# A change to a kernel

A Trainium2 kernel in Tile for eight cores. Each change is traced through the code before it is run; then its result is given, and at the end why.

## The inputs

From the reference program:

~~~python
D_MODEL = 1024
BATCH = 1
SEQ = 512
DEPTH = 1
PLE_DIM = 256
N_HEADS = 8
HEAD_DIM = 64
N_KV_HEADS = 2
HEADS_PER_GROUP = N_HEADS // N_KV_HEADS
L_CMP = 32
D_STRIDE = 16
CMP_HIDDEN = 256
L_SLC = 64
N_SEL = 16
WINDOW = 512
Q_BLOCK = 128
N_BUCKETS = 32
MAX_EXACT = N_BUCKETS // 2
MAX_DISTANCE = 128
D_CONV = D_MODEL // 2
CONV_WIDTH = 31
D_FF = 2816
FFN_CONV_WIDTH = 3
EPS = 1e-6
NEG = -1e30
FORCE = 1e4
N_CONV_IN = 2 * D_CONV
N_Q = N_HEADS * HEAD_DIM
N_KV = 6 * N_KV_HEADS * HEAD_DIM
N_NSA_GATE = 3 * N_HEADS
N_MERGE = 2 * D_MODEL
N_IN = N_CONV_IN + N_Q + N_KV + N_NSA_GATE + N_MERGE
kernel_name = "hybrid_conformer_nsa_gated_block"
_first_inputs = setup_float32
_narrow_inputs = setup_float32
~~~

## The kernel

This version passes the check below. Parts that the changes do not touch are left out, as marked.

~~~python
import numpy as np
import ml_dtypes
from concourse import mybir
import concourse.bass as bass
BF = mybir.dt.bfloat16
F32 = mybir.dt.float32
FR = mybir.dt.float32r
ALU = mybir.AluOpType
ACTF = mybir.ActivationFunctionType
AX = mybir.AxisListType
GROUPS = [list(range(8))]
W8 = ("core_a", "core_b", "hbm")
W4 = ("core_b", "hbm")
EPS = 1e-6
# ... lines 15 to 41 left out
def kernel(tc, ins, outs):
# ... lines 43 to 50 left out
    c_hot = nc.inline_tensor(_bias_onehot().astype(bf))
# ... lines 52 to 55 left out
    MULT, ADD, SUB, MAX, POW = ALU.mult, ALU.add, ALU.subtract, ALU.max, ALU.pow
    V, A, P, T, S = nc.vector, nc.scalar, nc.gpsimd, nc.tensor, nc.sync
    def stt(out, in0, s, in1, op0, op1, eng=None, **kw):
        return (eng or V).scalar_tensor_tensor(out=out, in0=in0, scalar=s, in1=in1, op0=op0, op1=op1, **kw)
    def ts(out, in0, s1, s2=None, op0=MULT, op1=None, eng=None):
        if s2 is None:
            return (eng or V).tensor_scalar(out=out, in0=in0, scalar1=s1, scalar2=None, op0=op0)
        else:
            return (eng or V).tensor_scalar(out=out, in0=in0, scalar1=s1, scalar2=s2, op0=op0, op1=op1)
    def tt(out, in0, in1, op, eng=None):
        return (eng or V).tensor_tensor(out=out, in0=in0, in1=in1, op=op)
    with tc.sbuf_pool(name="sb", bufs=1) as pool, \
            tc.tile_pool(name="ps", bufs=1, space=bass.MemoryType.PSUM) as psp, \
            tc.tile_pool(name="dr", bufs=1, space=bass.MemoryType.DRAM) as drp:
        def sb(shape, dt, name, tag=None):
            return pool.tile(shape, dt, name=name, tag=tag or name)
        def pg(shape, dt, name):
            return psp.tile(shape, dt, name=name, tag="g", bufs=7)
        wps = psp.tile([128, 512], F32, name="wps", tag="w", bufs=1)
        def warm(lhs, rhs, n):
            for _ in range(n):
                T.matmul(wps[0:lhs.shape[1], 0:rhs.shape[1]], lhs, rhs, start=True, stop=True)
        def gate(dma, inst):
            tc.add_manual_dep(dma.ins, inst.ins.name, mybir.DependencyInfo(mybir.DependencyClass.Sync, mybir.DependencyReason.DATA), reason="pace bulk loads")
        def exchange(pairs, pattern, stream=None):
            with tc.collective(replica_groups=GROUPS, shared_outs=[d for d, _ in pairs], sems=1, stream=stream) as cc:
                (recv,) = cc.sems
                n = 0
                for d, s in pairs:
                    kw = {"repeat": pattern} if "S" not in pattern.split("->")[0] else {"rearrange": pattern}
                    n += cc.remote_dma_broadcast_einops(d, s, remote_sem=recv, **kw)
                cc.wait_inc(recv, n, acquire=[d for d, _ in pairs])
        mats = sb([128, 320], BF, "mats")
        eye = mats[:, 0:128]
        eye2 = mats[:, 128:192]
        xr = sb([128, 4, 1024], BF, "xr")
        st1 = sb([8, 128], BF, "st1")
        st2 = sb([34, 64], BF, "st2")
        brow = sb([1, 64], BF, "brow")
        st3 = sb([32, 2, 64], BF, "st3")
        st4 = sb([8, 384], BF, "st4")
# ... lines 97 to 112 stand in the diff
        wi = ins["w_in"][0].rearrange("(k p) c -> p k c", p=128)
        zp_cm = tc.sbuf_pool(name="zp", bufs=1)
        zp = zp_cm.__enter__()
        def zt(shape, dt, name, tag=None):
            return zp.tile(shape, dt, name=name, tag=tag or name)
        r_kk = zt([128, 8, 2, 64], BF, "r_kk")
        r_q = zt([128, 8, 64], BF, "r_q")
        r_vg = zt([128, 8, 132], BF, "r_vg")
        r_a = zt([128, 8, 2, 64], BF, "r_a")
        r_u = zt([128, 8, 2, 64], BF, "r_u")
        r_m = zt([128, 8, 256], BF, "r_m")
        r_c1 = zt([128, 32, 64], BF, "r_c1")
        r_c2 = zt([64, 2, 64], BF, "r_c2")
        w_kk = zt([128, 8, 2, 64], FR, "w_kk")
        w_qq = zt([128, 8, 2, 64], FR, "w_qq")
        w_vg = zt([128, 8, 132], FR, "w_vg")
        w_a = zt([128, 8, 2, 64], FR, "w_a")
        w_u = zt([128, 8, 2, 64], FR, "w_u")
        w_m = zt([128, 8, 256], FR, "w_m")
# ... lines 132 to 137 stand in the diff
        for j in range(2):
            S.dma_start(out=r_a[:, :, j, :], in_=wi[:, :, bass.ds(o64 + (1536 + 128 * j), 64)])
        for j in range(2):
            S.dma_start(out=r_vg[:, :, 64 * j:64 * j + 64], in_=wi[:, :, bass.ds(o64 + (1920 + 256 * j), 64)])
# ... lines 142 to 331 stand in the diff
        wao = sb([128, 4, 1024], BF, "wao")
        wout = sb([128, 8, 1024], BF, "wout")
        wpl = sb([128, 2, 1024], BF, "wpl")
        gf = sb([128, 512], BF, "gf")
        gp = sb([128, 512], BF, "gp")
        gl = sb([128, 512], BF, "gl")
# ... lines 338 to 396 stand in the diff
        def bulk(out, in_):
            gate(S.dma_start(out=out, in_=in_), g_bulk)
        for q in range(4):
            bulk(out=wout[:, 2 * q:2 * q + 2, :], in_=ins["w_out"][0].rearrange("(k p) c -> p k c", p=128)[:, 2 * q:2 * q + 2, :])
        for h in range(2):
            bulk(out=xo[64 * h:64 * h + 64, :], in_=x[0, bass.ds(pid * 64, 64), 512 * h:512 * h + 512])
        for nm_, t in (("norm_ffn", gf), ("norm_ple", gp), ("norm_final", gl)):
            src = ins[nm_]
            for h in range(2):
                v = src[0:1, 512 * h:512 * h + 512] if nm_ != "norm_final" else src[512 * h:512 * h + 512].unsqueeze(0)
                bulk(out=t[64 * h:64 * h + 64, :], in_=v.broadcast_to([64, 512]))
        for gv in range(2):
            bulk(out=st4[3 * gv:3 * gv + 3, 0:352], in_=ins["ffn_dw_w"][0][:, bass.ds(pid * 352 + 2816 * gv, 352)])
# ... lines 410 to 480 stand in the diff
        with tc.sbuf_pool(name="fp", bufs=1, reuse_waits="tile") as fp:
            def ft(shape, dt, name, tag=None):
                return fp.tile(shape, dt, name=name, tag=tag or name)
            wup = ft([128, 8, 704], BF, "wup")
            for q in range(2):
                for gv in range(2):
                    gate(S.dma_start(out=wup[:, 4 * q:4 * q + 4, 352 * gv:352 * gv + 352],
                                     in_=ins["w_up"][0].rearrange("(k p) c -> p k c", p=128)[:, 4 * q:4 * q + 4, bass.ds(pid * 352 + 2816 * gv, 352)]), g_up)
            wdn = ft([128, 3, 1024], BF, "wdn")
# ... lines 490 to 504 left out
            def normT(xt, g, name):
# ... lines 506 to 511 left out
                for q in range(2):
                    ps = pg([128, 256], F32, name + "t")
                    for j in range(2):
                        T.matmul(ps[:, 128 * j:128 * j + 128], xg[:, 256 * q + 128 * j:256 * q + 128 * j + 128], dr[:], start=True, stop=True)
# ... lines 516 to 518 left out
                    else:
                        A.copy(o[:].rearrange("p k r -> p (k r)"), ps[:])
                    outs_.append(o)
                return outs_
            kmap = [0, 4, 1, 5, 2, 6, 3, 7]
# ... lines 524 to 530 stand in the diff
            hall = [ft([128, 8, 256], BF, "hall%d" % q) for q in range(2)]
            with tc.collective(replica_groups=GROUPS, shared_outs=[t[:] for t in hall], sems=2) as cc:
                n = [cc.remote_dma_broadcast_einops(hall[q][:], hT[q][:].rearrange("p k r -> p (k r)"), remote_sem=cc.sems[q], repeat="R p f -> S p R f") for q in range(2)]
# ... lines 534 to 540 stand in the diff
                T.transpose(pt[:, t, :], st4[:, 128 * t:128 * t + 128], eye[0:8, 0:8])
            V.tensor_copy(fw[:], pt[:])
            pT = ft([128, 2, 64], BF, "pT")
            pt = pg([128, 2, 64], BF, "ptpl")
            for k in range(2):
                T.transpose(pt[:, k, :], pr[:, 128 * k:128 * k + 128], eye[0:64, 0:64])
            V.tensor_copy(pT[:], pt[:])
            ppl = ft([128, 512], F32, "ppl")
            pq = rowmm(pT, wpl, 2, "pple")
            ts(ppl[:], pq[:], 0.5)
            warm(hT[1][:, 0:2].rearrange("p k r -> p (k r)"), hT[1][:].rearrange("p k r -> p (k r)"), 12)
            act = ft([128, 3, 512], BF, "act")
            res = {}
            def upmm(ps, t, gv, q):
# ... lines 555 to 579 stand in the diff
                gate(S.dma_start(out=wpg[:, 2 * q:2 * q + 2, :], in_=ins["w_ple_gate"][0].rearrange("(k p) c -> p k c", p=128)[:, 2 * q:2 * q + 2, :]), g_dn)
            for t in range(1, 3):
                for gv in range(2):
# ... lines 583 to 611 stand in the diff
                    cc.wait_inc(cc.sems[q], n[q], acquire=[dr_[q][:]])
            x2 = ft([128, 512], F32, "x2")
            xg2 = ft([128, 512], BF, "xg2")
            xnT = []
# ... lines 616 to 622 stand in the diff
                tt(x2[:, c], px2[:], x1[:, c], ADD)
                tt(xg2[:, c], x2[:, c], gp[:, c], MULT)
                ps = pg([128, 256], BF, "ptn")
                for j in range(2):
                    T.transpose(ps[:, 128 * j:128 * j + 128], xg2[:, 256 * q + 128 * j:256 * q + 128 * j + 128], eye)
# ... lines 628 to 630 left out
                else:
                    A.copy(o[:].rearrange("p k r -> p (k r)"), ps[:])
# ... lines 633 to 649 left out
            tt(xgl[:], x3[:], gl[:], MULT)
            fin = [ft([128, 256], BF, "fin%d" % q) for q in range(2)]
            fall = [ft([128, 8, 256], BF, "fall%d" % q, tag="hall%d" % q) for q in range(2)]
            for q in range(2):
                ts(fin[q][:], xgl[:, 256 * q:256 * q + 256], rr[:])
            with tc.collective(replica_groups=GROUPS, shared_outs=[t[:] for t in fall], sems=2) as cc:
                n = [cc.remote_dma_broadcast_einops(fall[q][:], fin[q][:], remote_sem=cc.sems[q], repeat="R p f -> S p R f") for q in range(2)]
                for q in range(2):
                    cc.wait_inc(cc.sems[q], n[q], acquire=[fall[q][:]])
            for q in range(2):
# ... lines 660 to 662 stand in the diff
~~~

## The check

Each version is built for the chip and then run in the instruction-level simulator with its race detector on. The run must end, and the outputs must be finite and agree with the reference within bounds. A version can fail by a data race, a semaphore race, a deadlock, NaN or inf, wrong values, a read of memory that it has not written, or a refusal by the build. The simulator fills memory that was never written with NaN and refuses most reads of bytes that still belong to an earlier tile. Tile gives a tile its slot at its first write; tiles of one tag take their slots in the order in which the code first writes them, while other ready work may be reordered; a deadlock over slots is found when the kernel is built.

## Change 1, to the kernel above

~~~diff
--- before.py
+++ after.py
@@ -97,16 +97,25 @@
         hot = sb([33, 1040], BF, "hot")
         relc = sb([32, 1], BF, "relc")
         gmt = sb([128, 2], F32, "gmt")
+        order = tc.manual_schedule()
+        order.__enter__()
         A.dma_start(out=mats[:], in_=c_mat[:, :])
         A.dma_start(out=st1[:], in_=ins["norm_mix"][0].rearrange("(k p) -> k p", p=128))
+        A.dma_start(out=relc[:], in_=ins["rel_bias"][:, :])
+        A.dma_start(out=hot[:], in_=c_hot[:, :])
         nc.scalar.preload_act_table_set("exp_and_others")
         for i in range(4):
             S.dma_start(out=xr[:, i, :], in_=x[0, 128 * i:128 * i + 128, :])
-        P.dma_start(out=relc[:], in_=ins["rel_bias"][:, :])
-        P.dma_start(out=hot[:], in_=c_hot[:, :])
+        P.dma_start(out=st3[:, 0, :], in_=ins["cmp_pe_k"][0])
+        P.dma_start(out=st3[:, 1, :], in_=ins["cmp_pe_v"][0])
+        P.dma_start(out=st2[0:31, :], in_=ins["conv_dw_w"][0])
+        P.dma_start(out=st2[31:32, :], in_=ins["conv_dw_b"][:, :])
+        P.dma_start(out=st2[32:33, :], in_=ins["conv_ln_g"][:, :])
+        P.dma_start(out=st2[33:34, :], in_=ins["conv_ln_b"][:, :])
+        P.dma_start(out=brow[:], in_=ins["conv_dw_b"][:, :])
         wz = sb([128, 512], BF, "wz")
         V.memset(wz[:], 0.0)
-        warm(wz[:, 0:128], wz[:], 10)
+        warm(wz[:, 0:128], wz[:], 12)
         pid = nc.partition_id()
         gid = pid // 4
         o64 = gid * 64
@@ -132,6 +141,7 @@
         wc1 = zt([128, 32, 64], FR, "wc1")
         wc2 = zt([64, 2, 64], FR, "wc2")
         xT = zt([128, 8, 512], FR, "xT")
+        blk = zt([128, 32, 32], FR, "blk")
         for j in range(2):
             S.dma_start(out=r_kk[:, :, j, :], in_=wi[:, :, bass.ds(o64 + (1792 + 256 * j), 64)])
         S.dma_start(out=r_q[:], in_=wi[:, :, bass.ds(pid * 64 + 1024, 64)])
@@ -142,190 +152,12 @@
         S.dma_start(out=r_vg[:, :, 128:132], in_=wi[:, :, bass.ds(pid * 3 + 2304, 4)])
         for j in range(2):
             S.dma_start(out=r_u[:, :, j, :], in_=wi[:, :, bass.ds(pid * 64 + 512 * j, 64)])
-        P.dma_start(out=st3[:, 0, :], in_=ins["cmp_pe_k"][0])
-        P.dma_start(out=st3[:, 1, :], in_=ins["cmp_pe_v"][0])
-        P.dma_start(out=st2[0:31, :], in_=ins["conv_dw_w"][0])
-        P.dma_start(out=st2[32:33, :], in_=ins["conv_ln_g"][:, :])
-        P.dma_start(out=st2[33:34, :], in_=ins["conv_ln_b"][:, :])
-        P.dma_start(out=st2[31:32, :], in_=ins["conv_dw_b"][:, :])
-        P.dma_start(out=brow[:], in_=ins["conv_dw_b"][:, :])
         S.dma_start(out=r_c1[0:64, :, :], in_=ins["w_ck1"][0].rearrange("(l d) h -> d l h", d=64))
         S.dma_start(out=r_c1[64:128, :, :], in_=ins["w_cv1"][0].rearrange("(l d) h -> d l h", d=64))
         S.dma_start(out=r_c2[:, 0, :], in_=ins["w_ck2"][0])
         S.dma_start(out=r_c2[:, 1, :], in_=ins["w_cv2"][0])
         S.dma_start(out=gmt[:], in_=c_gm[bass.ds(pid, 1), :].broadcast_to([128, 2]))
         S.dma_start(out=r_m[:], in_=wi[:, :, bass.ds(pid * 256 + 2328, 256)])
-        ones = sb([128, 128], FR, "ones")
-        onesf = sb([128, 128], F32, "onesf")
-        V.memset(onesf[:], 1.0)
-        onesb = sb([1, 128], BF, "onesb")
-        V.memset(onesb[:], 1.0)
-        mhalf = sb([128, 4], F32, "mhalf")
-        V.memset(mhalf[:], -0.5)
-        A2 = sb([128, 544], BF, "A2")
-        P.memset(A2[:], 0.0)
-        relb = sb([33, 128], BF, "relb")
-        V.memset(relb[:], -1e30)
-        V.tensor_copy(ones[:], onesf[:])
-        V.tensor_copy(relb[0:32, :], relc[:].to_broadcast([32, 128]))
-        rowv = sb([128, 1040], BF, "rowv", tag="shB")
-        for o, n in ((0, 512), (512, 512), (1024, 16)):
-            ps = pg([128, 512], F32, "pbias")
-            T.matmul(ps[:, 0:n], relb[:], hot[:, o:o + n], start=True, stop=True)
-            V.tensor_copy(rowv[:, o:o + n], ps[:, 0:n])
-        scr = drp.tile([128, 1040], BF, name="scr")
-        P.dma_start(out=scr[:, :], in_=rowv[:])
-        tb = sb([128, 912], BF, "tb")
-        sf = scr[:, :]
-        P.dma_start(out=tb[:], in_=bass.AP(sf.tensor, sf.offset + 127, [[1039, 128], [1, 912]]))
-        gcol = sb([128, 8], F32, "gcol")
-        pt = pg([128, 8], BF, "ptg")
-        T.transpose(pt[:], st1[:], eye[0:8, 0:8])
-        V.tensor_copy(gcol[:], pt[:])
-        ss = sb([128, 4], F32, "ss")
-        junk = sb([128, 1024], BF, "junk", tag="shA")
-        for i in range(4):
-            A.activation(junk[:], xr[:, i, :], ACTF.Square, accum_out=ss[:, i:i + 1])
-        P.tensor_copy(w_kk[:], r_kk[:])
-        for k in range(8):
-            pt = pg([128, 512], BF, "ptx")
-            for i in range(4):
-                T.transpose(pt[:, 128 * i:128 * i + 128], xr[:, i, 128 * k:128 * k + 128], eye)
-            if k in (0, 1, 2, 4, 6):
-                ts(xT[:, k, :], pt[:], gcol[:, k:k + 1])
-            else:
-                A.activation(xT[:, k, :], pt[:], ACTF.Copy, scale=gcol[:, k:k + 1])
-        rst = sb([128, 4], F32, "rst")
-        rsth = sb([128, 4], F32, "rsth")
-        ts(rst[:], ss[:], 1.0 / 1024, EPS, MULT, ADD)
-        tt(rst[:], rst[:], mhalf[:], POW, eng=P)
-        dg = sb([128, 4, 128], FR, "dg")
-        prb = pg([128, 512], F32, "prb")
-        for i in range(4):
-            ts(dg[:, i, :], eye, rst[:, i:i + 1])
-        ts(rsth[:], rst[:], 0.5)
-        for i in range(4):
-            T.matmul(prb[:, 128 * i:128 * i + 128], ones[:], dg[:, i, :], start=True, stop=True)
-        RB = sb([128, 512], F32, "RB")
-        A.copy(RB[:], prb[:])
-        V.tensor_copy(w_qq[:], r_q[:].unsqueeze(2).to_broadcast([128, 8, 2, 64]))
-        P.tensor_copy(w_a[:], r_a[:])
-        P.tensor_copy(w_vg[:], r_vg[:])
-        P.tensor_copy(w_u[:], r_u[:])
-        pt = pg([128, 32], BF, "ptp")
-        T.transpose(pt[:], st3[:].rearrange("l j d -> l (j d)"), eye[0:32, 0:32])
-        pe = sb([128, 32], F32, "pe")
-        V.tensor_copy(pe[:], pt[:])
-        pt = pg([64, 34], BF, "ptc")
-        T.transpose(pt[:], st2[:], eye[0:34, 0:34])
-        cw = sb([128, 34], F32, "cw")
-        V.tensor_copy(cw[0:64, :], pt[:])
-        V.tensor_copy(cw[64:128, :], pt[:])
-        wv = sb([128, 16], BF, "wv")
-        V.memset(wv[:], 0.0)
-        ts(wv[0:64, :], cw[0:64, 0:31:2], 0.5)
-        ts(wv[64:128, 1:16], cw[64:128, 1:31:2], 0.5)
-        lng = sb([128, 2], F32, "lng")
-        ts(lng[:], cw[:, 32:34], 0.5)
-        D = sb([128, 16, 64], BF, "D")
-        tt(D[:], eye2.unsqueeze(1).to_broadcast([128, 16, 64]), wv[:].unsqueeze(2).to_broadcast([128, 16, 64]), MULT, eng=P)
-        P.tensor_copy(wc1[:, 0:16], r_c1[:, 0:16])
-        V.tensor_copy(wc1[:, 16:32], r_c1[:, 16:32])
-        P.tensor_copy(wc2[:], r_c2[:])
-        P.tensor_copy(w_m[:, :, 0:128], r_m[:, :, 0:128])
-        V.tensor_copy(w_m[:, :, 128:256], r_m[:, :, 128:256])
-        def zmm(wk, name):
-            ps = pg([128, 512], F32, name)
-            for k in range(8):
-                T.matmul(ps[:], wk(k), xT[:, k, :], start=k == 0, stop=k == 7)
-            return ps
-        def fl(w):
-            return lambda k: w[:, k].rearrange("p j c -> p (j c)")
-        kk = sb([128, 512], FR, "kk")
-        qq = sb([128, 512], FR, "qq")
-        za = sb([128, 512], FR, "za")
-        uz = sb([128, 512], F32, "uz", tag="shA")
-        tt(kk[:], zmm(fl(w_kk), "zkk")[:], RB[:], MULT)
-        stt(qq[:], zmm(fl(w_qq), "zqq")[:], 0.125, RB[:], MULT, MULT)
-        tt(za[:], zmm(fl(w_a), "zza")[:], RB[:], MULT)
-        vv = sb([128, 4, 128], BF, "vv")
-        gt = sb([128, 4, 4], F32, "gt")
-        for i in range(4):
-            ps = pg([128, 132], F32, "zvg")
-            for k in range(8):
-                T.matmul(ps[:], xT[:, k, 128 * i:128 * i + 128], w_vg[:, k, :], start=k == 0, stop=k == 7)
-            A.activation(vv[:, i, :], ps[:, 0:128], ACTF.Copy, scale=rst[:, i:i + 1])
-            A.activation(gt[:, i, :], ps[:, 128:132], ACTF.Tanh, scale=rsth[:, i:i + 1])
-        ts(gt[:], gt[:], 0.5, 0.5, MULT, ADD)
-        tt(uz[:], zmm(fl(w_u), "zu")[:], RB[:], MULT)
-        tu = sb([64, 512], F32, "tu", tag="shB")
-        A.activation(tu[:], uz[64:128, :], ACTF.Tanh, scale=0.5)
-        stt(A2[0:64, 32:544], tu[:], 1.0, uz[0:64, :], ADD, MULT)
-        stt(A2[64:128, 33:544], tu[:, 0:511], 1.0, uz[0:64, 0:511], ADD, MULT)
-        blk = zt([128, 32, 32], FR, "blk")
-        V.memset(blk[:, :, 31:32].bitcast(F32), 0.0)
-        zav = za[:].rearrange("p (c l) -> p c l", l=16)
-        for q in range(2):
-            tt(blk[:, 16 * q:16 * q + 16, 0:31], zav[:, q:q + 31, :].rearrange("p c l -> p l c"),
-               pe[:, 16 * q:16 * q + 16].unsqueeze(2).to_broadcast([128, 16, 31]), ADD)
-        ph = [pg([64, 32], F32, "ph%d" % j) for j in range(2)]
-        for l in range(32):
-            for j in range(2):
-                T.matmul(ph[j][:], wc1[64 * j:64 * j + 64, l, :], blk[64 * j:64 * j + 64, l, :], start=l == 0, stop=l == 31)
-        hx = sb([64, 2, 32], F32, "hx")
-        for j in range(2):
-            V.tensor_copy(hx[:, j, :], ph[j][:])
-        h2 = sb([64, 2, 32], F32, "h2")
-        tt(h2[:], hx[:], hx[:], MULT)
-        ts(h2[:], h2[:], 0.044715, 1.0, MULT, ADD)
-        tt(h2[:], h2[:], hx[:], MULT)
-        A.activation(h2[:], h2[:], ACTF.Tanh, scale=0.7978845608028654)
-        hg = sb([64, 2, 32], FR, "hg")
-        stt(hg[:], h2[:], 1.0, hx[:], ADD, MULT)
-        pk = pg([64, 96], F32, "pk")
-        T.matmul(pk[:, 0:32], wc2[:, 0, :], hg[:, 0, :], start=True, stop=True)
-        T.matmul(pk[0:32, 32:96], hg[:, 1, :], wc2[:, 1, :], start=True, stop=True)
-        ck = sb([64, 96], FR, "ck")
-        V.memset(ck[:].bitcast(F32), 0.0)
-        V.tensor_copy(ck[:, 0:32], pk[:, 0:32])
-        V.tensor_copy(ck[0:32, 32:96], pk[0:32, 32:96])
-        cka = sb([64, 8, 96], FR, "cka")
-        exchange([(cka[:], ck[:])], "R p f -> S p R f", "ck")
-        PR = [sb([128, 2, 512], BF, "PR%d" % i) for i in range(2)]
-        PTs = [sb([128, 2, 512], BF, "PTs%d" % i) for i in range(2)]
-        oT = sb([64, 512], BF, "oT")
-        nm = sb([128, 4, 2], F32, "nm")
-        sm = sb([128, 4, 2], F32, "sm")
-        rs = sb([128, 4, 2], F32, "rs")
-        dgs = sb([128, 4, 3, 128], BF, "dgs")
-        def scores(i):
-            n = 128 * (i + 1)
-            sp = [pg([128, 512], F32, "sps%d" % b) for b in range(2)]
-            for b in range(2):
-                T.matmul(sp[b][:, 0:n], qq[64 * b:64 * b + 64, 128 * i:128 * i + 128], kk[64 * b:64 * b + 64, 0:n], start=True, stop=False)
-            pr_ = PR[i % 2]
-            for b in range(2):
-                T.matmul(sp[b][:, 0:n], eye, tb[:, 384 - 128 * i:384 - 128 * i + n], start=False, stop=True)
-                V.tensor_reduce(out=nm[:, i, b:b + 1], in_=sp[b][:, 0:n], axis=AX.X, op=MAX, negate=True)
-                A.activation(pr_[:, b, 0:n], sp[b][:, 0:n], ACTF.Exp, bias=nm[:, i, b:b + 1], accum_out=sm[:, i, b:b + 1])
-        def probs(i):
-            n = 128 * (i + 1)
-            V.reciprocal(rs[:, i, :], sm[:, i, :])
-            tt(rs[:, i, :], rs[:, i, :], gt[:, i, 1:3], MULT)
-            pts = PTs[i % 2]
-            for b in range(2):
-                ts(dgs[:, i, b, :], eye, rs[:, i, b:b + 1])
-                ps = pg([128, 512], F32, "pPT")
-                for j in range(i + 1):
-                    T.matmul(ps[:, 128 * j:128 * j + 128], PR[i % 2][:, b, 128 * j:128 * j + 128], dgs[:, i, b, :], start=True, stop=True)
-                if b == 0:
-                    V.tensor_copy(pts[:, b, 0:n], ps[:, 0:n])
-                else:
-                    A.copy(pts[:, b, 0:n], ps[:, 0:n])
-        def values(i, po):
-            for b in range(2):
-                for j in range(i + 1):
-                    T.matmul(po[:, 128 * i:128 * i + 128], vv[:, j, 64 * b:64 * b + 64], PTs[i % 2][:, b, 128 * j:128 * j + 128], start=i == 0 and b == 0 and j == 0, stop=False)
         xo = sb([128, 512], BF, "xo")
         pr = sb([64, 256], BF, "pr")
         wco = sb([128, 4, 1024], BF, "wco")
@@ -338,59 +170,251 @@
         for w, nm_ in ((wco, "w_conv_out"), (wao, "w_attn_out")):
             for q in range(4):
                 S.dma_start(out=w[:, q, :], in_=ins[nm_][0].rearrange("(r g p) c -> g r p c", g=4, p=16)[q])
-        scores(0)
-        scores(1)
-        pcv = pg([128, 4, 64], F32, "pcv")
-        for i in range(4):
-            T.matmul(pcv[:, i, :], onesb[:], brow[:], start=True, stop=False)
-            for m in range(16):
-                T.matmul(pcv[:, i, :], A2[:, 2 + 2 * m + 128 * i:2 + 2 * m + 128 * i + 128], D[:, m, :], start=False, stop=m == 15)
+        ones = sb([128, 128], FR, "ones")
+        onesf = sb([128, 128], F32, "onesf")
+        onesb = sb([1, 128], BF, "onesb")
+        mhalf = sb([128, 4], F32, "mhalf")
+        A2 = sb([128, 544], BF, "A2")
+        relb = sb([33, 128], BF, "relb")
+        rowv = sb([128, 1040], BF, "rowv", tag="shB")
+        scr = drp.tile([128, 1040], BF, name="scr")
+        tb = sb([128, 912], BF, "tb")
+        gcol = sb([128, 8], F32, "gcol")
+        ss = sb([128, 4], F32, "ss")
+        junk = sb([128, 1024], BF, "junk", tag="shA")
+        rst = sb([128, 4], F32, "rst")
+        rsth = sb([128, 4], F32, "rsth")
+        dg = sb([128, 4, 128], FR, "dg")
+        RB = sb([128, 512], F32, "RB")
+        pe = sb([128, 32], F32, "pe")
+        cw = sb([128, 34], F32, "cw")
+        wv = sb([128, 16], BF, "wv")
+        lng = sb([128, 2], F32, "lng")
+        D = sb([128, 16, 64], BF, "D")
+        kk = sb([128, 512], FR, "kk")
+        qq = sb([128, 512], FR, "qq")
+        za = sb([128, 512], FR, "za")
+        vv = sb([128, 4, 128], BF, "vv")
+        gt = sb([128, 4, 4], F32, "gt")
+        hx = sb([64, 2, 32], F32, "hx")
+        h2 = sb([64, 2, 32], F32, "h2")
+        hg = sb([64, 2, 32], FR, "hg")
+        ck = sb([64, 96], FR, "ck")
+        cka = sb([64, 8, 96], FR, "cka")
         stl = sb([128, 8], F32, "stl")
-        sqt = sb([128, 4, 64], F32, "sqt", tag="shC")
-        V.tensor_reduce(out=stl[:, 0:4], in_=pcv[:], axis=AX.X, op=ADD)
-        A.activation(sqt[:], pcv[:], ACTF.Square)
-        V.tensor_reduce(out=stl[:, 4:8], in_=sqt[:], axis=AX.X, op=ADD)
         sta = sb([128, 8, 8], F32, "sta")
-        exchange([(sta[:], stl[:])], "R p f -> S p R f", "st")
-        po = pg([64, 512], F32, "po")
+        gid_e = sb([64, 2, 64], FR, "gid_e")
+        kc = sb([64, 32], FR, "kc")
+        vc = sb([32, 64], BF, "vc")
+        cm = sb([128, 4], F32, "cm")
+        csum = sb([128, 4], F32, "csum")
+        Pc = sb([128, 4, 32], BF, "Pc")
+        rc = sb([128, 4], F32, "rc")
+        cmask = sb([128, 1], F32, "cmask")
+        PcT = sb([32, 4, 128], BF, "PcT")
         mgt = sb([128, 8, 2, 64], BF, "mgt")
+        mga = sb([128, 8, 2, 64], BF, "mga")
+        sred = sb([128, 8], F32, "sred")
+        lv = sb([128, 4], F32, "lv")
+        cn = sb([128, 4, 64], BF, "cn")
+        a3 = sb([64, 512], BF, "a3")
+        a3a = sb([128, 4, 64], BF, "a3a")
+        oa = sb([128, 4, 64], BF, "oa")
+        PR = [sb([128, 2, 512], BF, "PR%d" % i) for i in range(2)]
+        PTs = [sb([128, 2, 512], BF, "PTs%d" % i) for i in range(2)]
+        oT = sb([64, 512], BF, "oT")
+        nm = sb([128, 4, 2], F32, "nm")
+        sm = sb([128, 4, 2], F32, "sm")
+        rs = sb([128, 4, 2], F32, "rs")
+        dgs = sb([128, 4, 3, 128], BF, "dgs")
+        foldr = sb([128, 128], FR, "foldr")
+        V.memset(onesf[:], 1.0)
+        V.memset(onesb[:], 1.0)
+        V.memset(mhalf[:], -0.5)
+        V.memset(relb[:], -1e30)
+        V.memset(wv[:], 0.0)
+        V.memset(blk[:, :, 31:32].bitcast(F32), 0.0)
+        V.memset(ck[:].bitcast(F32), 0.0)
+        V.memset(st4[:, 352:384], 0.0)
+        V.memset(cmask[:], 1.0)
+        V.memset(A2[:], 0.0)
+        V.tensor_copy(ones[:], onesf[:])
+        P.affine_select(out=cmask[:], in_=cmask[:], compare_op=ALU.is_ge, fill=0.0, base=-31, pattern=[[0, 1]], channel_multiplier=1)
+        for i in range(4):
+            A.activation(junk[:], xr[:, i, :], ACTF.Square, accum_out=ss[:, i:i + 1])
+        pt = pg([128, 8], BF, "ptg")
+        T.transpose(pt[:], st1[:], eye[0:8, 0:8])
+        V.tensor_copy(gcol[:], pt[:])
+        V.tensor_copy(foldr[:], mats[:, 192:320])
+        V.tensor_copy(relb[0:32, :], relc[:].to_broadcast([32, 128]))
+        for h in range(2):
+            P.tensor_copy(w_kk[:, 4 * h:4 * h + 4], r_kk[:, 4 * h:4 * h + 4])
+        for k in range(8):
+            pt = pg([128, 512], BF, "ptx")
+            for i in range(4):
+                T.transpose(pt[:, 128 * i:128 * i + 128], xr[:, i, 128 * k:128 * k + 128], eye)
+            if k in (0, 1, 2, 4, 6):
+                ts(xT[:, k, :], pt[:], gcol[:, k:k + 1])
+            else:
+                A.activation(xT[:, k, :], pt[:], ACTF.Copy, scale=gcol[:, k:k + 1])
+            if k == 2:
+                ts(rst[:], ss[:], 1.0 / 1024, EPS, MULT, ADD)
+                tt(rst[:], rst[:], mhalf[:], POW, eng=P)
+        for o, n in ((0, 512), (512, 512), (1024, 16)):
+            ps = pg([128, 512], F32, "pbias")
+            T.matmul(ps[:, 0:n], relb[:], hot[:, o:o + n], start=True, stop=True)
+            A.copy(rowv[:, o:o + n], ps[:, 0:n])
+        V.tensor_copy(w_qq[:], r_q[:].unsqueeze(2).to_broadcast([128, 8, 2, 64]))
+        for i in range(4):
+            ts(dg[:, i, :], eye, rst[:, i:i + 1])
+        ts(rsth[:], rst[:], 0.5)
+        P.tensor_copy(w_a[:], r_a[:])
+        P.dma_start(out=scr[:, :], in_=rowv[:])
+        P.tensor_copy(w_vg[:], r_vg[:])
+        def zmm(wk, name):
+            ps = pg([128, 512], F32, name)
+            for k in range(8):
+                T.matmul(ps[:], wk(k), xT[:, k, :], start=k == 0, stop=k == 7)
+            return ps
+        def fl(w):
+            return lambda k: w[:, k].rearrange("p j c -> p (j c)")
+        zkk = zmm(fl(w_kk), "zkk")
+        pt = pg([64, 34], BF, "ptc")
+        T.transpose(pt[:], st2[:], eye[0:34, 0:34])
+        V.tensor_copy(cw[0:64, :], pt[:])
+        V.tensor_copy(cw[64:128, :], pt[:])
+        ts(wv[0:64, :], cw[0:64, 0:31:2], 0.5)
+        ts(wv[64:128, 1:16], cw[64:128, 1:31:2], 0.5)
+        ts(lng[:], cw[:, 32:34], 0.5)
+        pt = pg([128, 32], BF, "ptp")
+        T.transpose(pt[:], st3[:].rearrange("l j d -> l (j d)"), eye[0:32, 0:32])
+        V.tensor_copy(pe[:], pt[:])
+        sf = scr[:, :]
+        P.dma_start(out=tb[:], in_=bass.AP(sf.tensor, sf.offset + 127, [[1039, 128], [1, 912]]))
+        P.tensor_copy(w_u[:], r_u[:])
+        tt(D[:], eye2.unsqueeze(1).to_broadcast([128, 16, 64]), wv[:].unsqueeze(2).to_broadcast([128, 16, 64]), MULT, eng=P)
+        P.tensor_copy(wc1[:, 0:16], r_c1[:, 0:16])
+        P.tensor_copy(wc2[:], r_c2[:])
+        P.tensor_copy(w_m[:, :, 0:128], r_m[:, :, 0:128])
+        zqq = zmm(fl(w_qq), "zqq")
+        prb = pg([128, 512], F32, "prb")
+        for i in range(4):
+            T.matmul(prb[:, 128 * i:128 * i + 128], ones[:], dg[:, i, :], start=True, stop=True)
+        A.copy(RB[:], prb[:])
+        tt(kk[:], zkk[:], RB[:], MULT)
+        stt(qq[:], zqq[:], 0.125, RB[:], MULT, MULT)
+        tt(za[:], zmm(fl(w_a), "zza")[:], RB[:], MULT)
+        for i in range(4):
+            ps = pg([128, 132], F32, "zvg")
+            for k in range(8):
+                T.matmul(ps[:], xT[:, k, 128 * i:128 * i + 128], w_vg[:, k, :], start=k == 0, stop=k == 7)
+            A.activation(vv[:, i, :], ps[:, 0:128], ACTF.Copy, scale=rst[:, i:i + 1])
+            A.activation(gt[:, i, :], ps[:, 128:132], ACTF.Tanh, scale=rsth[:, i:i + 1])
+        zav = za[:].rearrange("p (c l) -> p c l", l=16)
+        for q in range(2):
+            tt(blk[:, 16 * q:16 * q + 16, 0:31], zav[:, q:q + 31, :].rearrange("p c l -> p l c"),
+               pe[:, 16 * q:16 * q + 16].unsqueeze(2).to_broadcast([128, 16, 31]), ADD)
+        V.tensor_copy(wc1[:, 16:32], r_c1[:, 16:32])
+        ts(gt[:], gt[:], 0.5, 0.5, MULT, ADD)
+        sps = {}
+        def scores(i):
+            n = 128 * (i + 1)
+            sp = [pg([128, 512], F32, "sps%d" % b) for b in range(2)]
+            sps[i] = sp
+            for b in range(2):
+                T.matmul(sp[b][:, 0:n], qq[64 * b:64 * b + 64, 128 * i:128 * i + 128], kk[64 * b:64 * b + 64, 0:n], start=True, stop=False)
+            for b in range(2):
+                T.matmul(sp[b][:, 0:n], eye, tb[:, 384 - 128 * i:384 - 128 * i + n], start=False, stop=True)
+        def softmax(i):
+            n = 128 * (i + 1)
+            for b in range(2):
+                V.tensor_reduce(out=nm[:, i, b:b + 1], in_=sps[i][b][:, 0:n], axis=AX.X, op=MAX, negate=True)
+                A.activation(PR[i % 2][:, b, 0:n], sps[i][b][:, 0:n], ACTF.Exp, bias=nm[:, i, b:b + 1], accum_out=sm[:, i, b:b + 1])
+        def scales(i):
+            V.reciprocal(rs[:, i, :], sm[:, i, :])
+            tt(rs[:, i, :], rs[:, i, :], gt[:, i, 1:3], MULT)
+            for b in range(2):
+                ts(dgs[:, i, b, :], eye, rs[:, i, b:b + 1])
+        def transp(i):
+            n = 128 * (i + 1)
+            pts = PTs[i % 2]
+            for b in range(2):
+                ps = pg([128, 512], F32, "pPT")
+                for j in range(i + 1):
+                    T.matmul(ps[:, 128 * j:128 * j + 128], PR[i % 2][:, b, 128 * j:128 * j + 128], dgs[:, i, b, :], start=True, stop=True)
+                if b == 0:
+                    V.tensor_copy(pts[:, b, 0:n], ps[:, 0:n])
+                else:
+                    A.copy(pts[:, b, 0:n], ps[:, 0:n])
+        def values(i):
+            for b in range(2):
+                for j in range(i + 1):
+                    T.matmul(po[:, 128 * i:128 * i + 128], vv[:, j, 64 * b:64 * b + 64], PTs[i % 2][:, b, 128 * j:128 * j + 128], start=i == 0 and b == 0 and j == 0, stop=False)
         def mergegate(j):
             ps = zmm(lambda k: w_m[:, k, 128 * j:128 * j + 128], "zm%d" % j)
             tmp = sb([128, 512], F32, "mtmp%d" % j, tag="sh" + "CD"[j])
             tt(tmp[:], ps[:], RB[:], MULT)
             A.activation(mgt[:, :, j, :], tmp[:].rearrange("p (s f) -> p s f", s=8), ACTF.Tanh, scale=0.5)
-        probs(0)
+        scores(0)
+        softmax(0)
+        scores(1)
+        softmax(1)
+        uz = sb([128, 512], F32, "uz", tag="shA")
+        tu = sb([64, 512], F32, "tu", tag="shB")
+        tt(uz[:], zmm(fl(w_u), "zu")[:], RB[:], MULT)
+        A.activation(tu[:], uz[64:128, :], ACTF.Tanh, scale=0.5)
+        scales(0)
+        stt(A2[0:64, 32:544], tu[:], 1.0, uz[0:64, :], ADD, MULT)
+        stt(A2[64:128, 33:544], tu[:, 0:511], 1.0, uz[0:64, 0:511], ADD, MULT)
+        ph = [pg([64, 32], F32, "ph%d" % j) for j in range(2)]
+        for l in range(32):
+            for j in range(2):
+                T.matmul(ph[j][:], wc1[64 * j:64 * j + 64, l, :], blk[64 * j:64 * j + 64, l, :], start=l == 0, stop=l == 31)
+        for j in range(2):
+            V.tensor_copy(hx[:, j, :], ph[j][:])
+        tt(h2[:], hx[:], hx[:], MULT)
+        ts(h2[:], h2[:], 0.044715, 1.0, MULT, ADD)
+        tt(h2[:], h2[:], hx[:], MULT)
+        A.activation(h2[:], h2[:], ACTF.Tanh, scale=0.7978845608028654)
+        transp(0)
+        stt(hg[:], h2[:], 1.0, hx[:], ADD, MULT)
+        po = pg([64, 512], F32, "po")
+        values(0)
         scores(2)
-        values(0, po)
-        mergegate(0)
-        probs(1)
+        softmax(2)
+        scales(1)
+        pk = pg([64, 96], F32, "pk")
+        T.matmul(pk[:, 0:32], wc2[:, 0, :], hg[:, 0, :], start=True, stop=True)
+        T.matmul(pk[0:32, 32:96], hg[:, 1, :], wc2[:, 1, :], start=True, stop=True)
+        V.tensor_copy(ck[:, 0:32], pk[:, 0:32])
+        V.tensor_copy(ck[0:32, 32:96], pk[0:32, 32:96])
+        exchange([(cka[:], ck[:])], "R p f -> S p R f", "ck")
+        pcv = pg([128, 4, 64], F32, "pcv")
+        def conv(i):
+            T.matmul(pcv[:, i, :], onesb[:], brow[:], start=True, stop=False)
+            for m in range(16):
+                T.matmul(pcv[:, i, :], A2[:, 2 + 2 * m + 128 * i:2 + 2 * m + 128 * i + 128], D[:, m, :], start=False, stop=m == 15)
+        conv(0)
+        conv(1)
+        transp(1)
+        conv(2)
+        values(1)
+        conv(3)
+        scales(2)
+        sqt = sb([128, 4, 64], F32, "sqt", tag="shC")
+        V.tensor_reduce(out=stl[:, 0:4], in_=pcv[:], axis=AX.X, op=ADD)
+        A.activation(sqt[:], pcv[:], ACTF.Square)
         scores(3)
-        values(1, po)
-        mergegate(1)
-        sred = sb([128, 8], F32, "sred")
-        V.tensor_reduce(out=sred[:], in_=sta[:].rearrange("p r f -> p f r"), axis=AX.X, op=ADD)
-        ts(sred[:], sred[:], 1.0 / 512)
-        lv = sb([128, 4], F32, "lv")
-        tt(lv[:], sred[:, 0:4], sred[:, 0:4], MULT)
-        tt(lv[:], sred[:, 4:8], lv[:], SUB)
-        ts(lv[:], lv[:], EPS, op0=ADD)
-        tt(lv[:], lv[:], mhalf[:], POW, eng=P)
-        cn = sb([128, 4, 64], BF, "cn")
-        pcn = pg([64, 512], BF, "pcn")
-        for i in range(4):
-            ts(cn[:, i, :], pcv[:, i, :], sred[:, i:i + 1], lv[:, i:i + 1], SUB, MULT)
-            T.transpose(pcn[:, 128 * i:128 * i + 128], cn[:, i, :], eye)
-        ld = sb([64, 512], F32, "ld", tag="shA")
-        th = sb([64, 512], F32, "th", tag="shB")
-        ts(ld[:], pcn[:], lng[0:64, 0:1], lng[0:64, 1:2], MULT, ADD)
-        A.activation(th[:], ld[:], ACTF.Tanh)
-        a3 = sb([64, 512], BF, "a3")
-        stt(a3[:], th[:], 1.0, ld[:], ADD, MULT)
-        a3a = sb([128, 4, 64], BF, "a3a")
-        exchange([(a3a[:, g], a3[16 * g:16 * g + 16].rearrange("p (s f) -> p s f", s=8)) for g in range(4)], "R p S f -> S (R p) f", "a3")
-        gid_e = sb([64, 2, 64], FR, "gid_e")
+        V.tensor_reduce(out=stl[:, 4:8], in_=sqt[:], axis=AX.X, op=ADD)
+        exchange([(sta[:], stl[:])], "R p f -> S p R f", "st")
+        softmax(3)
+        V.tensor_copy(w_m[:, :, 128:256], r_m[:, :, 128:256])
         for j in range(2):
             ts(gid_e[:, j, :], eye[0:64, 0:64], gmt[0:64, j:j + 1])
+        mergegate(0)
+        transp(2)
+        values(2)
+        scales(3)
         pk2 = pg([64, 96], F32, "pk2")
         for r in range(8):
             g_bulk = T.matmul(pk2[:], gid_e[:, r // 4, :], cka[:, r, :], start=r == 0, stop=r == 7)
@@ -410,71 +434,73 @@
             bulk(out=st4[6 + gv:7 + gv, 0:352], in_=ins["ffn_dw_b"][:, bass.ds(pid * 352 + 2816 * gv, 352)])
         bulk(out=pr[:], in_=ins["p"][0, 0])
         bulk(out=wpl[:], in_=ins["w_ple"][0].rearrange("(k p) c -> p k c", p=128))
-        kc = sb([64, 32], FR, "kc")
-        vc = sb([32, 64], BF, "vc")
         V.tensor_copy(kc[:], pk2[:, 0:32])
         V.tensor_copy(vc[:], pk2[0:32, 32:96])
+        mergegate(1)
+        exchange([(mga[:].rearrange("p r j f -> p r (j f)"), mgt[:].rearrange("p s j f -> p s (j f)"))], "R p S f -> S p R f", "mg")
         pcb = pg([128, 4, 32], F32, "pcb")
         for i in range(4):
             T.matmul(pcb[:, i, :], qq[0:64, 128 * i:128 * i + 128], kc[:], start=True, stop=False)
             T.matmul(pcb[:, i, :], eye, tb[:, 415 - 128 * i:415 - 128 * i + 497:16], start=False, stop=True)
-        cm = sb([128, 4], F32, "cm")
-        csum = sb([128, 4], F32, "csum")
-        Pc = sb([128, 4, 32], BF, "Pc")
         V.tensor_reduce(out=cm[:], in_=pcb[:], axis=AX.X, op=MAX, negate=True)
         for i in range(4):
             A.activation(Pc[:, i, :], pcb[:, i, :], ACTF.Exp, bias=cm[:, i:i + 1], accum_out=csum[:, i:i + 1])
-        rc = sb([128, 4], F32, "rc")
+        transp(3)
+        V.tensor_reduce(out=sred[:], in_=sta[:].rearrange("p r f -> p f r"), axis=AX.X, op=ADD)
+        ts(sred[:], sred[:], 1.0 / 512)
+        tt(lv[:], sred[:, 0:4], sred[:, 0:4], MULT)
+        tt(lv[:], sred[:, 4:8], lv[:], SUB)
+        ts(lv[:], lv[:], EPS, op0=ADD)
+        tt(lv[:], lv[:], mhalf[:], POW, eng=P)
+        values(3)
         V.reciprocal(rc[:], csum[:])
         tt(rc[:], rc[:], gt[:, :, 0], MULT)
-        cmask = sb([128, 1], F32, "cmask")
-        P.memset(cmask[:], 1.0)
-        P.affine_select(out=cmask[:], in_=cmask[:], compare_op=ALU.is_ge, fill=0.0, base=-31, pattern=[[0, 1]], channel_multiplier=1)
         tt(rc[:, 0:1], rc[:, 0:1], cmask[:], MULT)
-        PcT = sb([32, 4, 128], BF, "PcT")
-        ps = pg([32, 4, 128], F32, "pPc")
+        ppc = pg([32, 4, 128], F32, "pPc")
         for i in range(4):
             ts(dgs[:, i, 2, :], eye, rc[:, i:i + 1])
-            T.matmul(ps[:, i, :], Pc[:, i, :], dgs[:, i, 2, :], start=True, stop=True)
-        V.tensor_copy(PcT[:], ps[:])
-        probs(2)
-        values(2, po)
-        probs(3)
-        values(3, po)
-        mga = sb([128, 8, 2, 64], BF, "mga")
-        exchange([(mga[:].rearrange("p r j f -> p r (j f)"), mgt[:].rearrange("p s j f -> p s (j f)"))], "R p S f -> S p R f", "mg")
+            T.matmul(ppc[:, i, :], Pc[:, i, :], dgs[:, i, 2, :], start=True, stop=True)
+        for h in range(2):
+            (V.tensor_copy if h == 0 else A.copy)(PcT[:, 2 * h:2 * h + 2], ppc[:, 2 * h:2 * h + 2])
         for i in range(4):
             T.matmul(po[:, 128 * i:128 * i + 128], vc[:], PcT[:, i, :], start=False, stop=i == 3)
         V.tensor_copy(oT[:, 0:256], po[:, 0:256])
         A.copy(oT[:, 256:512], po[:, 256:512])
-        oa = sb([128, 4, 64], BF, "oa")
         exchange([(oa[:, g], oT[16 * g:16 * g + 16].rearrange("p (s f) -> p s f", s=8)) for g in range(4)], "R p S f -> S (R p) f")
+        pcn = pg([64, 512], BF, "pcn")
+        for i in range(4):
+            ts(cn[:, i, :], pcv[:, i, :], sred[:, i:i + 1], lv[:, i:i + 1], SUB, MULT)
+            T.transpose(pcn[:, 128 * i:128 * i + 128], cn[:, i, :], eye)
+        ld = sb([64, 512], F32, "ld", tag="shA")
+        th = sb([64, 512], F32, "th", tag="shB")
+        ts(ld[:], pcn[:], lng[0:64, 0:1], lng[0:64, 1:2], MULT, ADD)
+        A.activation(th[:], ld[:], ACTF.Tanh)
+        stt(a3[:], th[:], 1.0, ld[:], ADD, MULT)
+        exchange([(a3a[:, g], a3[16 * g:16 * g + 16].rearrange("p (s f) -> p s f", s=8)) for g in range(4)], "R p S f -> S (R p) f", "a3")
         y0 = sb([128, 8, 64], F32, "y0", tag="shC")
         y1 = sb([128, 8, 64], F32, "y1", tag="shD")
         yT = sb([128, 8, 64], BF, "yT")
-        yc = pg([128, 8, 64], F32, "yc")
-        for d in range(8):
-            for r in range(4):
-                T.matmul(yc[:, d, :], wco[:, r, 128 * d:128 * d + 128], a3a[:, r, :], start=r == 0, stop=r == 3)
-        stt(y0[:], mga[:, 0:4].rearrange("p r j f -> p (r j) f"), 1.0, yc[:], ADD, MULT)
-        warm(oT[:, 0:128], oT[:, 0:256], 8)
+        ya, yc = [], []
+        for lst, w, src in ((ya, wao, oa), (yc, wco, a3a)):
+            for h in range(2):
+                ps = pg([128, 4, 64], F32, "ya")
+                lst.append(ps)
+                for d in range(4):
+                    for r in range(4):
+                        T.matmul(ps[:, d, :], w[:, r, 512 * h + 128 * d:512 * h + 128 * d + 128], src[:, r, :], start=r == 0, stop=r == 3)
         for h in range(2):
-            ya = pg([128, 4, 64], F32, "ya")
-            for d in range(4):
-                for r in range(4):
-                    T.matmul(ya[:, d, :], wao[:, r, 512 * h + 128 * d:512 * h + 128 * d + 128], oa[:, r, :], start=r == 0, stop=r == 3)
             d = slice(4 * h, 4 * h + 4)
-            stt(y1[:, d], mga[:, 4 + 2 * h:6 + 2 * h].rearrange("p r j f -> p (r j) f"), 1.0, ya[:], ADD, MULT)
+            stt(y0[:, d], mga[:, 4 + 2 * h:6 + 2 * h].rearrange("p r j f -> p (r j) f"), 1.0, ya[h][:], ADD, MULT)
+        for h in range(2):
+            d = slice(4 * h, 4 * h + 4)
+            stt(y1[:, d], mga[:, 2 * h:2 * h + 2].rearrange("p r j f -> p (r j) f"), 1.0, yc[h][:], ADD, MULT)
             g_up = tt(yT[:, d], y1[:, d], y0[:, d], ADD)
-        warm(oa[:].rearrange("p r f -> p (r f)")[:, 0:128], oa[:].rearrange("p r f -> p (r f)"), 4)
         def rowmm(lhs, w, nk, name, kmap=lambda k: k):
             ps = pg([128, 512], F32, name)
             for k in range(nk):
                 for h in range(2):
                     T.matmul(ps[64 * h:64 * h + 64, :], lhs[:, k, :], w[:, kmap(k), 512 * h:512 * h + 512], start=k == 0, stop=k == nk - 1)
             return ps
-        foldr = sb([128, 128], FR, "foldr")
-        V.tensor_copy(foldr[:], mats[:, 192:320])
         x1 = sb([128, 512], F32, "x1")
         px = rowmm(yT, wout, 8, "px1")
         zp_cm.__exit__(None, None, None)
@@ -524,7 +550,7 @@
             for h in range(2):
                 c = slice(256 * h, 256 * h + 256)
                 stt(x1[:, c], px[:, c], 0.5, xo[:, c], MULT, ADD)
-            warm(yT[:, 0:2].rearrange("p d r -> p (d r)"), yT[:, 0:4].rearrange("p d r -> p (d r)"), 20)
+            warm(yT[:, 0:2].rearrange("p d r -> p (d r)"), yT[:, 0:4].rearrange("p d r -> p (d r)"), 9)
             hT = normT(x1, gf, "n1")
             gelu_w = ft([1, 2], F32, "gelu_w")
             A.activation(gelu_w[:], x1[0:1, 0:2], ACTF.Gelu_apprx_tanh)
@@ -534,7 +560,6 @@
                 for q in range(2):
                     cc.wait_inc(cc.sems[q], n[q], acquire=[hall[q][:]])
             hav = [t[:].rearrange("p R (k r) -> p R k r", k=4) for t in hall]
-            V.memset(st4[:, 352:384], 0.0)
             fw = ft([128, 3, 8], F32, "fw")
             pt = pg([128, 3, 8], BF, "ptf")
             for t in range(3):
@@ -555,25 +580,26 @@
                 m = 128 if t < 2 else 96
                 for k in range(4):
                     T.matmul(ps[0:m, :], wup[:, kmap[4 * q + k], 352 * gv + 128 * t:352 * gv + 128 * t + m], hav[q][:, :, k, :], start=q == 0 and k == 0, stop=q == 1 and k == 3)
-            def uppost(ps, t, gv):
+            def upevac(ps, t, gv):
                 m = 128 if t < 2 else 96
                 ac = ft([128, 512], F32, "ac%d%d" % (t, gv), tag="ac%d" % ((2 * t + gv) % 4))
                 ev = A.activation(ac[0:m], ps[0:m], ACTF.Identity, bias=fw[0:m, t, 6 + gv:7 + gv], scale=fw[0:m, t, 3 * gv + 2:3 * gv + 3])
                 stt(ac[0:m, 1:512], ps[0:m, 0:511], fw[0:m, t, 3 * gv + 1:3 * gv + 2], ac[0:m, 1:512], MULT, ADD)
                 stt(ac[0:m, 2:512], ps[0:m, 0:510], fw[0:m, t, 3 * gv:3 * gv + 1], ac[0:m, 2:512], MULT, ADD)
-                if gv == 0:
-                    A.activation(ac[0:m], ac[0:m], ACTF.Gelu_apprx_tanh)
-                    res[t] = ac
-                else:
-                    tt(act[0:m, t, :], res[t][0:m], ac[0:m], MULT)
+                res[t, gv] = ac
                 return ev
+            def upact(t):
+                m = 128 if t < 2 else 96
+                A.activation(res[t, 0][0:m], res[t, 0][0:m], ACTF.Gelu_apprx_tanh)
+                tt(act[0:m, t, :], res[t, 0][0:m], res[t, 1][0:m], MULT)
             pu = {}
             for gv in range(2):
                 pu[gv] = pg([128, 512], F32, "pup")
                 upmm(pu[gv], 0, gv, 0)
             for gv in range(2):
                 upmm(pu[gv], 0, gv, 1)
-                g_dn = uppost(pu[gv], 0, gv)
+                g_dn = upevac(pu[gv], 0, gv)
+            upact(0)
             gate(S.dma_start(out=wdn[:, 0:2, :], in_=ins["w_down"][0][0:256, :].rearrange("(k p) c -> p k c", p=128)), g_dn)
             gate(S.dma_start(out=wdn[0:96, 2, :], in_=ins["w_down"][0][256:352, :]), g_dn)
             for q in range(4):
@@ -583,29 +609,35 @@
                     ps = pg([128, 512], F32, "pup")
                     for q in range(2):
                         upmm(ps, t, gv, q)
-                    uppost(ps, t, gv)
+                    upevac(ps, t, gv)
+                upact(t)
             ds_ = [ft([128, 8, 256], BF, "ds%d" % q) for q in range(2)]
             dr_ = [ft([128, 8, 256], BF, "dr%d" % q) for q in range(2)]
             pd = {}
-            for q in range(2):
-                for s in range(8):
-                    if s % 2 == 0:
-                        pdt = pg([128, 2, 256], F32, "pdn")
-                    pd[q, s] = pdt
-                    for t in range(2):
+            def dn01(q, u):
+                pdt = pg([128, 2, 256], F32, "pdn")
+                pd[q, u] = pdt
+                for t in range(2):
+                    for j in range(2):
+                        s = 2 * u + j
                         for h in range(2):
-                            T.matmul(pdt[64 * h:64 * h + 64, s % 2, :], act[:, t, 64 * s:64 * s + 64], wdn[:, t, 512 * h + 256 * q:512 * h + 256 * q + 256],
-                                     start=s % 2 == 0 and t == 0, stop=False)
-            for q in range(2):
-                for s in range(8):
+                            T.matmul(pdt[64 * h:64 * h + 64, j, :], act[:, t, 64 * s:64 * s + 64], wdn[:, t, 512 * h + 256 * q:512 * h + 256 * q + 256],
+                                     start=t == 0 and j == 0, stop=False)
+            def dn2(q, u):
+                for j in range(2):
+                    s = 2 * u + j
                     for h in range(2):
-                        T.matmul(pd[q, s][64 * h:64 * h + 64, s % 2, :], act[0:96, 2, 64 * s:64 * s + 64], wdn[0:96, 2, 512 * h + 256 * q:512 * h + 256 * q + 256],
-                                 start=False, stop=s % 2 == 1)
-                    if s % 2 == 1:
-                        if s % 4 == 1:
-                            V.tensor_copy(ds_[q][:, s - 1:s + 1, :], pd[q, s][:])
-                        else:
-                            A.copy(ds_[q][:, s - 1:s + 1, :], pd[q, s][:])
+                        T.matmul(pd[q, u][64 * h:64 * h + 64, j, :], act[0:96, 2, 64 * s:64 * s + 64], wdn[0:96, 2, 512 * h + 256 * q:512 * h + 256 * q + 256],
+                                 start=False, stop=j == 1)
+                (V.tensor_copy if u % 2 == 0 else A.copy)(ds_[q][:, 2 * u:2 * u + 2, :], pd[q, u][:])
+            for q, n_ in ((0, 4), (1, 3)):
+                for u in range(n_):
+                    dn01(q, u)
+            for u in range(4):
+                dn2(0, u)
+            dn01(1, 3)
+            for u in range(4):
+                dn2(1, u)
             with tc.collective(replica_groups=GROUPS, shared_outs=[t[:] for t in dr_], sems=2) as cc:
                 n = [cc.remote_dma_broadcast_einops(dr_[q][:], ds_[q][:], remote_sem=cc.sems[q], rearrange="R p S f -> S p R f") for q in range(2)]
                 for q in range(2):
@@ -616,7 +648,7 @@
             for q in range(2):
                 c = slice(256 * q, 256 * q + 256)
                 if q == 0:
-                    warm(ds_[1][:, 0, 0:128], ds_[1][:, 0, :], 10)
+                    warm(ds_[1][:, 0, 0:128], ds_[1][:, 0, :], 8)
                 px2 = pg([128, 256], F32, "px2")
                 for r in range(8):
                     T.matmul(px2[:], eye, dr_[q][:, r, :], start=r == 0, stop=r == 7)
@@ -660,3 +692,4 @@
                 for h in range(2):
                     o = 512 * h + 256 * q
                     (S if h == 0 else A).dma_start(out=out[0, :, o:o + 256].rearrange("(R r) c -> r R c", r=64), in_=fall[q][64 * h:64 * h + 64])
+        order.__exit__(None, None, None)
~~~

### Trace

1. The diff, in its order.
 - Head: `tc.manual_schedule()` is entered. `relc` and `hot` move to the A queue, the `st2`, `st3` and `brow` loads move forward on the P queue, and `warm` goes from 10 to 12.
 - `blk` is declared earlier in `zp`.
 - The middle section is removed and rewritten. Tile declarations are gathered and memsets grouped. `probs` splits into `scales` and `transp`, `scores` into `scores` and `softmax`, and the convolution into `conv(i)`. The exchange order becomes ck, st, mg, attention, a3.
 - `rowv` is evacuated on A, `A2` is memset on V, and `PcT` is evacuated in two halves on V and A.
 - `yc` becomes two half tiles, as `ya` was already, with `y0` and `y1` changing roles. Two warms go and two shrink.
 - FFN: `uppost` becomes `upevac` plus `upact`. The down projection becomes `dn01`/`dn2` with a 4+3+1 order on tag g.
 - `order.__exit__` closes at the end.

2. Can a fixed program order deadlock on the seven g slots? Live tiles are counted at each first write.
 - `ptg`, the `ptx` tiles and the `pbias` tiles are each read right after being written.
 - `zkk` stays until `tt(kk[:], zkk[:], RB[:], MULT)`. Meanwhile `ptc` and `ptp` come and go, then `zqq` and `prb`: at most 3 live.
 - `scores(0)` holds 2, and `softmax(0)` reads both before `scores(1)`.
 - `po` lives from `values(0)` to the `oT` copies, and `pcv` from `conv(0)` to the `cn` loop.
 - `scores(3)` is therefore at 4: `po`, `pcv` and two `sps`.
 - `pk2` makes 3 and is read by `kc`/`vc` before `mergegate(1)`.
 - `pcb`, the `pPT` tiles and `ppc` keep the total under 6.
 - `ya` and `yc` take 4, with `po`, `pcv` and `pcn` already read.

3. Down projection. `((0, 4), (1, 3))` opens 4+3 = 7 tiles, exactly the limit. The `pup` tiles have had their last read in `upevac`, before any `dn01`. `dn2(0, 0)` to `dn2(0, 3)` write no new tile and each ends in a copy, so `dn01(1, 3)` reuses the slot of `pd[0, 0]`. Nothing that it needs lies later on PE. The count reaches seven and never eight.

4. Is any wait directed forward in program order?
 - The gates use `g_bulk` (pk2 matmul), `g_up` (the `yT` add) and `g_dn` (an `upevac` activation). Each is issued before its DMA.
 - P runs `w_kk`, the POW at `k == 2`, `w_a`, the `scr` store, `w_vg`, then the `tb` load. The store needs `rowv`, from A copies of `pbias`, which need `relb` and `hot`. None of these waits on a later P instruction.
 - A squares into `ss` before the `ptx` copies, and V reads `ss` at `k == 2`. No cycle appears.
 - Across cores, every core runs the same exchange sequence. Each `exchange` issues its sends before `cc.wait_inc`, and no source depends on a later exchange. For instance, `stl` for st needs only `pcv` and `sqt`.

5. Are two-buffer tiles overwritten early?
 - `PR[0]`: written by `softmax(0)`, read by `transp(0)`, rewritten by `softmax(2)` after it.
 - `PR[1]`: `softmax(1)`, `transp(1)`, `softmax(3)`, `transp(3)`.
 - `PTs[0]`: `transp(0)`, `values(0)`, `transp(2)`, `values(2)`.
 - `PTs[1]`: `transp(1)`, `values(1)`, `transp(3)`, `values(3)`.
 - `dgs[:, i]` is filled by `scales(i)` before `transp(i)` for all four, and `gt` is finished before `scores(0)`.
 The order is sound for every i.

6. Shared tags.
 - shA: `junk`, `uz`, `ld`. `uz` is last read by the two `A2` writes.
 - shB: `rowv`, `tu`, `th`. `rowv` is last read by the `scr` store, before `tu`.
 - shC: `sqt`, `mtmp0`, `y0`. The reduce into `stl[:, 4:8]` precedes `mergegate(0)`.
 - shD: `mtmp1`, `y1`.
 The code's write order is the use order in each.

7. Reads before writes, and closures.
 - `values` and `conv` use `po` and `pcv`, assigned before their first call. `sps[i]` is set in `scores(i)`.
 - `wv` is zeroed, then both halves are filled, before `D`. Column 0 of the upper half keeps its zero.
 - `A2` is zeroed before its two `stt` writes. The last conv slice ends at 2+30+384+128 = 544, its width.
 - `ck` is zeroed early, then two blocks are copied in, then it is sent.
 - `blk[:, :, 31:32]` is zeroed; the other 31 columns come from `za` and `pe`.
 - `wc1[:, 16:32]` and `w_u` are written before `ph` and `zu`, and `w_m[:, :, 128:256]` before `mergegate(1)`.
 - `st4[:, 352:384]` is zeroed, and the bulk loads fill the rest before the transposes.
 - The `tb` access ends at 127+127·1039+911 = 132991, under 133120, after the store to `scr`.

8. PSUM bits. The Trainium skill's PSUM page says that `first_mm` clears the whole bank's bits on the written quadrants, not data.
 - In `dn01`, `start=t==0 and j==0` is set for h = 0 (partitions 0–63) and h = 1 (64–127), which are different quadrants. At t = 0, j = 1 the bits of its columns are clear, so it overwrites; t = 1 and `dn2` add. No second start reaches that bank.
 - `po` has one start, in `values(0)`. Other columns are overwritten first and then added to, and the `vc` matmuls come last.
 - `conv(i)` restarts the `pcv` bank only after group i−1 ended. Interleaved `transp` and `values` use other tiles.

9. Could V and A collide on the `ppc` bank in the split `PcT` copy? The two engines touch one tile in the same bank, which that page calls an error if simultaneous. Tile serialises same-bank pairs of two engines within a tensor, and `manual_schedule` as printed names an order and no dropping of semaphores. The `oT` pair has the same form and rests on that tracker too.

10. Operands. `A2` and `cmask` are memset in SBUF on V, and `affine_select` on P reads SBUF. `rowv` is an ACT read of PSUM with bf16 output in SBUF. The new `y0`/`y1` `stt` forms have one PSUM input and one SBUF input. P touches no PSUM.

11. Are the merge values right? `ya` is `wao` with `oa`, and meets `mga[:, 4+2h:6+2h]`. `yc` is `wco` with `a3a`, and meets `mga[:, 2h:2h+2]`, whose 2·2 rows match four d values. The old code paired conv with 0:4 and attention with 4:8, so the sum into `yT` is the same.

12. FFN. The `ac` tags run 0, 1, 2, 3, 0, 1. `upact(0)` is done before t = 2 reuses ac0 and ac1. `act[0:m, t]` gets gelu of the gv = 0 result times the gv = 1 result, as before. `ds_[1][:, 0]`, read by the shortened warm, is written by `dn2(1, 0)`.

13. Left-out lines hold parts of `normT` and the tail. They do not use the renamed functions as far as the printed text shows.

14. Weighing: no fault is found. The riskiest new access is the eighth down-projection tile under a fixed order with seven slots, closed by `dn2(0, u)` coming before `dn01(1, 3)`. What remains uncertain is the inner working of `manual_schedule` with the collectives' streams. The forecast is a pass.

Verdict before the run: it passes the check (chance of passing: 77 in 100).

### Result

The version passed the check.

## Why change 1 passed

A near version deadlocked:

~~~text
concourse.bass_interp.DeadlockException: Deadlock detected!
Tile pdn_1220 (needed by I-1221, InstMatmult from kernel.py::624) is waiting for a slot of tag 'g' of pool 'ps' (bufs=7); all of that tag's slots are held by pdn_1157, pdn_1166, pdn_1175, pdn_1184, pdn_1193, pdn_1202, pdn_1211.
If the tiles on a line above must be live at the same time, raise bufs= for their tag or give some of them another tag.
Core 0, ins I-1222, InstMatmult from kernel.py::624 deadlocked waiting for instruction I-1221, InstMatmult from kernel.py::624 to start in instruction I-1222
[cut]
~~~

From that version to this one:

~~~diff
--- before.py
+++ after.py
@@ -615,23 +615,28 @@
             dr_ = [ft([128, 8, 256], BF, "dr%d" % q) for q in range(2)]
             pd = {}
-            for q in range(2):
-                for s in range(8):
-                    if s % 2 == 0:
-                        pdt = pg([128, 2, 256], F32, "pdn")
-                    pd[q, s] = pdt
-                    for t in range(2):
+            def dn01(q, u):
+                pdt = pg([128, 2, 256], F32, "pdn")
+                pd[q, u] = pdt
+                for t in range(2):
+                    for j in range(2):
+                        s = 2 * u + j
                         for h in range(2):
-                            T.matmul(pdt[64 * h:64 * h + 64, s % 2, :], act[:, t, 64 * s:64 * s + 64], wdn[:, t, 512 * h + 256 * q:512 * h + 256 * q + 256],
-                                     start=s % 2 == 0 and t == 0, stop=False)
-            for q in range(2):
-                for s in range(8):
+                            T.matmul(pdt[64 * h:64 * h + 64, j, :], act[:, t, 64 * s:64 * s + 64], wdn[:, t, 512 * h + 256 * q:512 * h + 256 * q + 256],
+                                     start=t == 0 and j == 0, stop=False)
+            def dn2(q, u):
+                for j in range(2):
+                    s = 2 * u + j
                     for h in range(2):
-                        T.matmul(pd[q, s][64 * h:64 * h + 64, s % 2, :], act[0:96, 2, 64 * s:64 * s + 64], wdn[0:96, 2, 512 * h + 256 * q:512 * h + 256 * q + 256],
-                                 start=False, stop=s % 2 == 1)
-                    if s % 2 == 1:
-                        if s % 4 == 1:
-                            V.tensor_copy(ds_[q][:, s - 1:s + 1, :], pd[q, s][:])
-                        else:
-                            A.copy(ds_[q][:, s - 1:s + 1, :], pd[q, s][:])
+                        T.matmul(pd[q, u][64 * h:64 * h + 64, j, :], act[0:96, 2, 64 * s:64 * s + 64], wdn[0:96, 2, 512 * h + 256 * q:512 * h + 256 * q + 256],
+                                 start=False, stop=j == 1)
+                (V.tensor_copy if u % 2 == 0 else A.copy)(ds_[q][:, 2 * u:2 * u + 2, :], pd[q, u][:])
+            for q, n_ in ((0, 4), (1, 3)):
+                for u in range(n_):
+                    dn01(q, u)
+            for u in range(4):
+                dn2(0, u)
+            dn01(1, 3)
+            for u in range(4):
+                dn2(1, u)
             with tc.collective(replica_groups=GROUPS, shared_outs=[t[:] for t in dr_], sems=2) as cc:
                 n = [cc.remote_dma_broadcast_einops(dr_[q][:], ds_[q][:], remote_sem=cc.sems[q], rearrange="R p S f -> S p R f") for q in range(2)]
~~~

Under `order = tc.manual_schedule()` the code's order is kept, so the place most easily broken is the down projection on tag g with `bufs=7`. It needs eight `pdn` tiles: two q by four u.

The near version first ran the t = 0 and t = 1 matmuls for all eight, and only afterwards the loop with the `act[0:96, 2, ...]` matmuls and the copies into `ds_`. Its message says that `pdn_1220` waits for a slot while seven `pdn` tiles hold all of tag g. The `act[0:96, 2, ...]` matmuls, which the copies that would free a slot need, come after the eighth tile's first write on PE, so the wait can never be met.

This version opens `((0, 4), (1, 3))`, which is seven tiles. It then runs `dn2(0, u)` for four u, each ending in a copy out, and only then `dn01(1, 3)`. The eighth first write thus comes after the last reads that free slots. The rule, that a tile takes its slot at first write and waits while all are held, comes from the message and the stated slot rule.

The unmodified kernel has the same loop without a manual schedule; there other ready work may be reordered, which likely let the finishing matmuls and copies run first.

On a chip. No chip run of this version is shown, and a pass in the simulator leaves that open.

The trace in hindsight. The forecast was right, and step 3 decided it: seven tiles, four copies out, then the eighth. The near version's message confirms that this count was the risk.

Step 2's counts hold, but its list is not complete: between `scores(3)` and `pk2` it passes over the tiles of `mergegate(0)` and `transp(2)`. Each of these is read soon after it is written, so "`pk2` makes 3" is still right and the count stays under seven.

Step 12 says "The `ac` tags run 0, 1, 2, 3, 0, 1", which recounts correctly from `(2 * t + gv) % 4`. Step 7's 132991 and 544 also hold.

Step 9 rests partly on a guess about what `manual_schedule` keeps. Step 13 rests on left-out lines.

To carry over. When a manual schedule fixes the order of a loop that opens more PSUM tiles than its tag has slots, count the first writes up to the first releasing read, and see that the excess tile comes after it.
